# A change to a kernel

A Trainium2 kernel in Tile. Each change is traced through the code before it is run; then its result is given, and at the end why.

## The inputs

From the reference program:

~~~python
D_MODEL = 1024
BATCH = 1
SEQ = 128
DEPTH = 2
DEC_BATCH = 1
DEC_SEQ = 1024
PAST_LEN = 256
F32 = jnp.float32
GRID_W = 64
N_HEADS = 8
N_KV = 2
HEAD_DIM = 64
Q_GROUP = N_HEADS // N_KV
ATT_WIDTH = N_HEADS * HEAD_DIM
KV_WIDTH = N_KV * HEAD_DIM
ROPE_AXIS_DIM = HEAD_DIM // 2
ROPE_THETA = 10000.0
Q_BLOCK = 128
SC_WIDTH = D_MODEL - ATT_WIDTH
CONV_WIDTH = 3
C_HEADS = 8
C_DK = D_MODEL // C_HEADS
C_DV = D_MODEL // C_HEADS
C_WIDTH = C_HEADS * C_DK
CHUNK = 32
D_FF = 2816
N_ATTN_LAYERS = (DEPTH + 1) // 2
N_REC_LAYERS = DEPTH // 2
EVEN_IN_WIDTH = ATT_WIDTH + 2 * KV_WIDTH + 3 * SC_WIDTH
EVEN_SPLITS = (ATT_WIDTH, ATT_WIDTH + KV_WIDTH, ATT_WIDTH + 2 * KV_WIDTH,
               ATT_WIDTH + 2 * KV_WIDTH + SC_WIDTH, ATT_WIDTH + 2 * KV_WIDTH + 2 * SC_WIDTH)
ALPHA = (2 * DEPTH) ** 0.25
BETA = (8 * DEPTH) ** -0.25
EPS = 1e-6
kernel_name = 'hybrid_diffusion_prefix_trunk_step'
_drawn_inputs = setup_inputs
def setup_inputs(seed: int = 0) -> dict:
    key = jax.random.key(seed)
    ks = jax.random.split(key, 25)
    def nrm(idx, shape, scale):
        return jax.random.normal(ks[idx], shape, F32) * scale
    d_in = D_MODEL ** -0.5
    return {
        'x_prompt': nrm(0, (BATCH, SEQ, D_MODEL), 1.0),
        'x_sample': nrm(1, (DEC_BATCH, DEC_SEQ, D_MODEL), 1.0),
        'cache_k': nrm(2, (DEC_BATCH, N_ATTN_LAYERS, PAST_LEN, N_KV, HEAD_DIM), 1.0),
        'cache_v': nrm(3, (DEC_BATCH, N_ATTN_LAYERS, PAST_LEN, N_KV, HEAD_DIM), 1.0),
        'state_hgrn': nrm(4, (DEC_BATCH, N_REC_LAYERS, 2, C_HEADS, C_DK, C_DV), 0.5),
        'c': nrm(5, (DEC_BATCH, D_MODEL), 1.0),
        'c_ctx': nrm(6, (D_MODEL,), 1.0),
        'w_mod': nrm(7, (DEPTH, D_MODEL, 6 * D_MODEL), 0.5 * d_in),
        'b_mod': nrm(8, (DEPTH, 6 * D_MODEL), 0.02),
        'ln1_g': 1.0 + nrm(9, (DEPTH, D_MODEL), 0.02),
        'ln1_b': nrm(10, (DEPTH, D_MODEL), 0.02),
        'ln2_g': 1.0 + nrm(11, (DEPTH, D_MODEL), 0.02),
        'ln2_b': nrm(12, (DEPTH, D_MODEL), 0.02),
        'attn_w_in': nrm(13, (N_ATTN_LAYERS, D_MODEL, EVEN_IN_WIDTH), d_in),
        'attn_q_gain': 1.0 + nrm(14, (N_ATTN_LAYERS, HEAD_DIM), 0.02),
        'attn_k_gain': 1.0 + nrm(15, (N_ATTN_LAYERS, HEAD_DIM), 0.02),
        'sconv_w': nrm(16, (N_ATTN_LAYERS, CONV_WIDTH, SC_WIDTH), CONV_WIDTH ** -0.5),
        'attn_w_out': nrm(17, (N_ATTN_LAYERS, ATT_WIDTH + SC_WIDTH, D_MODEL), (ATT_WIDTH + SC_WIDTH) ** -0.5 * BETA),
        'hgrn_w_in': nrm(18, (N_REC_LAYERS, D_MODEL, 5 * C_WIDTH), d_in),
        'hgrn_lb_logits': nrm(19, (DEPTH, 2, C_WIDTH), 0.5),
        'hgrn_norm_g': 1.0 + nrm(20, (N_REC_LAYERS, C_DV), 0.02),
        'hgrn_w_out': nrm(21, (N_REC_LAYERS, C_WIDTH, D_MODEL), C_WIDTH ** -0.5 * BETA),
        'ffn_w_up': nrm(22, (DEPTH, D_MODEL, 2 * D_FF), d_in),
        'ffn_conv_w': nrm(23, (DEPTH, CONV_WIDTH, 2 * D_FF), CONV_WIDTH ** -0.5),
        'ffn_w_down': nrm(24, (DEPTH, D_FF, D_MODEL), D_FF ** -0.5 * BETA),
    }
def setup_inputs(seed=0):
    import zlib
    import numpy as np
    out = dict(_drawn_inputs(seed))
    spreads = {}
    factors = {'cache_k': 8.0,
     'cache_v': 8.0,
     'state_hgrn': 8.0,
     'attn_q_gain': 8.0,
     'attn_k_gain': 9.023,
     'hgrn_norm_g': 48.764}
    for name, (base, spread) in spreads.items():
        noise = np.random.default_rng([zlib.crc32(name.encode()), seed]).standard_normal(out[name].shape)
        drawn = base * np.exp(spread * noise) if base else spread * noise
        out[name] = jnp.asarray(drawn.astype(out[name].dtype))
    for name, factor in factors.items():
        out[name] = (out[name] * factor).astype(out[name].dtype)
    return out
~~~

## The kernel

This version passes the check below. Parts that the changes do not touch are left out, as marked.

~~~python
from contextlib import ExitStack
import numpy as np
import concourse.bass as bass
import concourse.tile as tile
from concourse import mybir
from concourse.masks import make_identity
F32 = mybir.dt.float32
F32R = mybir.dt.float32r
U8 = mybir.dt.uint8
I32 = mybir.dt.int32
AF = mybir.ActivationFunctionType
ALU = mybir.AluOpType
ET = mybir.EngineType
AX = mybir.AxisListType
PSUM = bass.MemoryType.PSUM
P = 128
D = 1024
KT = 8
NT = 9
NTOK = 1152
# ... lines 21 to 27 left out
PW = 1160
IW = 388
OW = 386
# ... lines 31 to 39 left out
    [(1, 384, 386, 384)],
    [(1, 768, 770, 384)],
]
FGROUPS = [[0, 1], [2, 3, 4, 5], [6, 7, 8, 9], [10, 11, 12, 13], [14, 15, 16, 17], [18, 19, 20, 21]]
def r32(ap):
    return ap.bitcast(F32)
def oidx(t):
# ... lines 47 to 54 stand in the diff
    def __init__(self, halves):
        self.halves = halves
    def ks(self, k, kk, c0, n):
        return self.halves[k // 4][:, k % 4:k % 4 + kk, c0:c0 + n]
    def k(self, k, c0, n):
        return self.halves[k // 4][:, k % 4, c0:c0 + n]
def build(tc, ins, outs, consts):
    nc = tc.nc
    ctx = ExitStack()
    mm = nc.tensor.matmul
    cst = ctx.enter_context(tc.tile_pool(name="cst", reuse_waits="tile", bufs=1))
    wp = ctx.enter_context(tc.tile_pool(name="wp", reuse_waits="tile", bufs=1))
    hp = ctx.enter_context(tc.tile_pool(name="hp", reuse_waits="tile", bufs=1))
    def mm3(ps, l, r, start, stop):
        mm(ps, l[0], r[0], start=start, stop=False)
        mm(ps, l[0], r[1], start=False, stop=False)
        mm(ps, l[1], r[0], start=False, stop=stop)
    def wload(src, a, b):
# ... lines 73 to 77 left out
        nc.scalar.activation(hi[:, :n], raw[:, :n], AF.Copy)
# ... lines 79 to 81 left out
    def wcols(w, c0, n=P):
        return w[:, c0:c0 + n].rearrange("(k p) f -> p k f", p=P)
    def zero_pads(t, cols=((0, 1), (129, 130), (1154, PW))):
        for a, b in cols:
            nc.vector.tensor_copy(t[:, :, a:b], zt[:, 0:1].unsqueeze(1).to_broadcast([P, 4, b - a]))
    ident = cst.tile([P, P], F32, name="ident")
    make_identity(nc, ident)
    zt = cst.tile([P, 1], F32, name="zt")
    nc.vector.memset(zt, 0.0)
    mhalf = cst.tile([P, 8], F32, name="mhalf")
    nc.vector.memset(mhalf, -0.5)
    colA = cst.tile([P, P], F32, name="colA")
    colB = cst.tile([P, P], F32, name="colB")
    colL = cst.tile([P, 64], F32, name="colL")
    fcw = cst.tile([P, 264], F32, name="fcw")
    sil = cst.tile([P, 2, KT], F32, name="sil")
    mods = cst.tile([P, 2, 2, 48], F32, name="mods")
    s1 = cst.tile([P, 2, KT], F32, name="s1")
    hgb = cst.tile([P, 2, 2, 2, 2, KT], F32, name="hgb")
    lbc = cst.tile([P, 2, 16], F32, name="lbc")
    def mod_col(l, cond, j, k):
        return mods[:, l, cond, j * KT + k:j * KT + k + 1]
    def mod_chunk(l, f0, psp, tag):
        wm = ins["w_mod"][l].rearrange("(k p) f -> p k f", p=P)
        acc = accp.tile([P, 2, 512], F32, tag="macc", name="macc")
        for kk in range(0, KT, 2):
            raw = accp.tile([P, 1024], F32, tag="mraw", bufs=mbufs, name="mraw")
            nc.sync.dma_start(raw.rearrange("p (a b) -> p a b", b=512), wm[:, kk:kk + 2, f0:f0 + 512])
            for k in (kk, kk + 1):
                r = raw[:, (k - kk) * 512:(k - kk + 1) * 512]
                for cond in range(2):
                    if k == 0:
                        nc.vector.tensor_scalar(acc[:, cond, :], r, sil[:, cond, k:k + 1], None, op0=ALU.mult)
                    else:
                        nc.vector.scalar_tensor_tensor(acc[:, cond, :], r, sil[:, cond, k:k + 1],
                                                       acc[:, cond, :], op0=ALU.mult, op1=ALU.add)
        def finish():
            c0 = f0 // P
            for cond in range(2):
                ps = psp.tile([P, 512], F32, tag=tag, name="mps")
                for f in range(4):
                    nc.tensor.transpose(ps[:, f * P:(f + 1) * P], acc[:, cond, f * P:(f + 1) * P], ident)
                m = mods[:, l, cond, c0:c0 + 4]
                nc.vector.tensor_reduce(m, ps.rearrange("p (f k) -> p f k", k=P), axis=AX.X, op=ALU.add)
                nc.vector.tensor_tensor(m, m, colA[:, l * 48 + c0:l * 48 + c0 + 4], op=ALU.add)
        pending.append(finish)
    pending = []
    def mod_finish():
        while pending:
            pending.pop(0)()
    def new_h(padded=True):
        hT = tuple(Halves([hp.tile([P, 4, PW], F32R, tag=f"h{q}{a}", name=f"h{q}{a}") for a in range(2)])
                   for q in range(2))
        if padded:
            for t in hT:
                for half in t.halves:
                    zero_pads(half)
        return hT
    def ln_scales(l, i):
# ... lines 141 to 143 left out
        for cond in range(2):
            o = hgb[:, l, i, cond]
            nc.vector.tensor_scalar(o[:, 1, :], mods[:, m, cond, (j + 1) * KT:(j + 2) * KT], 1.0, None, op0=ALU.add)
            nc.vector.tensor_tensor(o[:, 0, :], o[:, 1, :], g, op=ALU.mult)
            nc.vector.tensor_tensor(o[:, 1, :], o[:, 1, :], b, op=ALU.mult)
            nc.vector.tensor_tensor(o[:, 1, :], o[:, 1, :], mods[:, m, cond, j * KT:(j + 1) * KT], op=ALU.add)
    def ln_group(c, y, l, i, tbank, bank, xn_tile, small, tmp=None, hT=None, segs=None, resid=None, final=None):
        xns = ln_stats(c, y, tbank, xn_tile, small, resid, final)
        if final is None:
            ln_out(c, y, l, i, xns, bank, tmp, hT, segs)
    def ln_stats(c, y, tbank, xn_tile, small, resid=None, final=None):
        xns = []
        for t in range(3 * c, 3 * c + 3):
            xn = xn_tile(t)
            st = small.tile([P, 2, 6], F32, tag="bst", bufs=3, name="bst")
            mv = small.tile([P, 4], F32, tag="bmv", bufs=3, name="bmv")
            rr = resid(t) if resid is not None else None
            srcs = [None, None]
            for hf in range(2):
                ps = tbank()
                for k in range(4):
                    nc.tensor.transpose(ps[:, k * P:(k + 1) * P], y[:, 4 * hf + k, t * P:(t + 1) * P], ident)
                half = xn[:, hf * 512:(hf + 1) * 512]
                if rr is not None:
                    nc.vector.scalar_tensor_tensor(half, rr[:, hf * 512:(hf + 1) * 512], ALPHA, ps,
                                                   op0=ALU.mult, op1=ALU.add)
                    srcs[hf] = half
                else:
                    srcs[hf] = ps
                nc.vector.bn_stats(st[:, hf, :], srcs[hf])
# ... lines 174 to 178 left out
            if rr is not None:
                srcs = [xn]
            w = D // len(srcs)
            for a, src in enumerate(srcs):
                nc.scalar.activation(xn[:, a * w:(a + 1) * w], src, AF.Identity, bias=mv[:, 3:4], scale=mv[:, 2:3])
            if final is None:
# ... lines 185 to 195 stand in the diff
            t2 = tmp()[:, :768].rearrange("p (a b) -> p a b", b=384)
            for k in (k0, k0 + 1):
                ps = bank()
                for q in range(3):
                    nc.tensor.transpose(ps[:, q * P:(q + 1) * P], xns[q][:, k * P:(k + 1) * P], ident)
# ... lines 201 to 212 stand in the diff
            off = 0
            for cond, h0, n in segs:
                hi = hT[0].ks(k0, 2, h0, n)
                lo = hT[1].ks(k0, 2, h0, n)
                nc.scalar.activation(hi, t2[:, :, off:off + n], AF.Copy)
                nc.gpsimd.tensor_tensor(lo, t2[:, :, off:off + n], r32(hi), op=ALU.subtract)
                off += n
# ... lines 220 to 222 left out
    hT = new_h()
    def bank(name):
        return pd.tile([P, 512], F32, tag="d", name=name)
    with ExitStack() as st:
        pd = st.enter_context(tc.tile_pool(name="pdS", reuse_waits="tile", bufs=5, space=PSUM))
        sp = st.enter_context(tc.tile_pool(name="sp", reuse_waits="tile", bufs=1))
# ... lines 229 to 238 left out
        ps = bank("psA")
        nc.tensor.transpose(ps[:, 0:P], rA, ident)
        nc.vector.tensor_copy(colA, ps[:, 0:P])
        nc.scalar.activation(sil.rearrange("p c k -> p (c k)"), ps[:, 96:112], AF.Silu)
        sel = sp.tile([4, 2], F32, name="sel")
        nc.vector.tensor_tensor(sel, ident[0:4, 0:2], ident[0:4, 2:4], op=ALU.add)
# ... lines 245 to 248 left out
        def load_x(q):
            cols = slice(q * 256, (q + 1) * 256)
            xq.append(sp.tile([P, NT, 256], F32, tag="xq", bufs=3, name="xq"))
            nc.sync.dma_start(xq[q][:, 1:, :], ins["x_sample"][0].rearrange("(t p) d -> p t d", p=P)[:, :, cols])
            nc.sync.dma_start(xq[q][:, 0, :], ins["x_prompt"][0][:, cols])
        psk = pu.tile([P, 3, 512], F32, tag="u", name="psu")
        wm = ins["w_mod"][0].rearrange("(k p) (j f) -> p k j f", p=P, j=6)
        def modulation(b):
            parts = []
            for a in range(2):
# ... lines 259 to 264 left out
                nc.scalar.activation(hi, r3, AF.Copy)
                nc.vector.tensor_tensor(lo, r3, r32(hi), op=ALU.subtract)
                parts.append((hi, lo))
            psr = bank("psr")
            for a in range(2):
                for k in range(4):
                    for n, part in enumerate(parts[a]):
                        mm(psr[0:4, 0:256], cs[:, 4 * a + k, :], part[:, k, :], start=a + k + n == 0,
                           stop=a * k * n == 3)
            row = sp.tile([4, 256], F32, tag="row", bufs=2, name="row")
            nc.scalar.activation(row, psr[0:4, 0:256], AF.Copy)
            psm = psr[:, 256:260]
            for j in range(2):
                mm(psm[:, 2 * j:2 * j + 2], row[:, j * P:(j + 1) * P], sel, start=True, stop=True)
            for j in range(2):
                m = mods[:, 0, :, j * KT + b]
                nc.vector.tensor_tensor(m, psm[:, 2 * j:2 * j + 2], colA[:, j * KT + b:j * KT + b + 1]
                                        .to_broadcast([P, 2]), op=ALU.add)
            nc.vector.tensor_scalar(s1[:, :, b], mods[:, 0, :, KT + b], 1.0, None, op0=ALU.add)
        def modulate(b):
            ht = sp.tile([P, NTOK], F32, tag="ht", bufs=2, name="ht")
            for c in (2, 1, 0):
                ps = bank("psx")
                for q in range(3):
                    nc.tensor.transpose(ps[:, q * P:(q + 1) * P], xq[b // 2][:, 3 * c + q, b % 2 * P:(b % 2 + 1) * P],
                                        ident)
# ... lines 291 to 316 left out
        ps = bank("psB")
# ... lines 318 to 320 left out
        ps = bank("psC")
# ... lines 322 to 348 left out
        ps = pu.tile([P, 3, 512], F32, tag="u", name="psu")
# ... lines 350 to 355 left out
    with ExitStack() as st:
        wk = st.enter_context(tc.tile_pool(name="wk", reuse_waits="tile", bufs=1))
# ... lines 358 to 395 left out
        for j in (4, 5, 0, 1, 2, 3):
# ... lines 397 to 403 left out
            for c in (2, 1, 0):
# ... lines 405 to 411 left out
                t0, n, off = (1, 2, P) if c == 0 else (3 * c, 3, 0)
# ... lines 413 to 426 left out
                nc.vector.tensor_reduce(ss[:, :6], sq.rearrange("p (g d) -> p g d", d=HD),
                                        axis=AX.X, op=ALU.add)
                nc.vector.tensor_scalar(ss[:, :6], ss[:, :6], 1.0 / HD, EPS, op0=ALU.mult, op1=ALU.add)
                nc.gpsimd.tensor_tensor(ss[:, :6], ss[:, :6], mhalf[:, :6], op=ALU.pow)
                nc.vector.tensor_tensor(qn.rearrange("p (g d) -> p g d", d=HD),
                                        qn.rearrange("p (g d) -> p g d", d=HD),
                                        ss[:, :6].unsqueeze(2).to_broadcast([P, 6, HD]), op=ALU.mult)
                g = gains[:, 1 if j == 4 else 0].rearrange("p a b -> p (a b)")
                nc.vector.tensor_tensor(qn.rearrange("p (t d) -> p t d", d=P),
                                        qn.rearrange("p (t d) -> p t d", d=P),
                                        g.unsqueeze(1).to_broadcast([P, 3, P]), op=ALU.mult)
                t1 = work([P, 384], "t1")
                t2 = work([P, 384], "t2")
                nc.vector.tensor_tensor(t1[:, :m], qn[:, off:off + m],
                                        ctab[:, t0 - 1:t0 - 1 + n, :].rearrange("p t d -> p (t d)"), op=ALU.mult)
                x4 = qn[:, off:off + m].rearrange("p (g s d) -> p g s d", s=2, d=16)
                s4 = stab[:, t0 - 1:t0 - 1 + n, :].rearrange("p t d -> p (t d)").rearrange(
                    "p (g s d) -> p g s d", s=2, d=16)
                o4 = t2[:, :m].rearrange("p (g s d) -> p g s d", s=2, d=16)
                for s in range(2):
                    nc.gpsimd.tensor_tensor(o4[:, :, s, :], x4[:, :, 1 - s, :], s4[:, :, s, :], op=ALU.mult)
                if j == 4:
                    nc.vector.tensor_tensor(kn[:, t0:t0 + n, :], t1[:, :m].rearrange("p (t d) -> p t d", d=P),
                                            t2[:, :m].rearrange("p (t d) -> p t d", d=P), op=ALU.add)
                    if c == 0:
                        nc.sync.dma_start(outs[2][0, 0].rearrange("t h d -> t (h d)"), qn[:, 0:P])
                        nc.scalar.activation(kn[:, 0, :], qn[:, 0:P], AF.Copy)
# ... lines 454 to 456 left out
                else:
                    dst = qtok[:, :, j * P:(j + 1) * P]
                    if c == 0:
                        nc.scalar.activation(dst[:, 0, :], qn[:, 0:P], AF.Copy)
                    nc.vector.tensor_tensor(dst[:, t0:t0 + n, :], t1[:, :m].rearrange("p (t d) -> p t d", d=P),
                                            t2[:, :m].rearrange("p (t d) -> p t d", d=P), op=ALU.add)
    sp_ = ap.enter_context(tc.tile_pool(name="scp", reuse_waits="tile", bufs=1))
    sc32 = sp_.tile([P, 4, SW], F32, name="sc32")
    with ExitStack() as st:
        wk = st.enter_context(tc.tile_pool(name="wkc", reuse_waits="tile", bufs=1))
# ... lines 467 to 469 left out
        for j in range(4):
# ... lines 471 to 473 left out
            nc.scalar.activation(cg, ps[:, :, :IW], AF.Copy)
# ... lines 475 to 479 left out
            yv = wk.tile([P, 3, OW], F32, tag="cg", bufs=2, name="yv")
            nc.scalar.activation(yv, pr[:, :, 1:1 + OW], AF.Copy, scale=cw[1])
            nc.vector.scalar_tensor_tensor(yv, pr[:, :, 0:OW], cw[0], yv, op0=ALU.mult, op1=ALU.add)
            nc.vector.scalar_tensor_tensor(yv, pr[:, :, 2:2 + OW], cw[2], yv, op0=ALU.mult, op1=ALU.add)
# ... lines 484 to 487 left out
            nc.vector.tensor_tensor(sc32[:, j, :].rearrange("p (a b) -> p a b", b=OW), ps[:, :, :OW], yv,
# ... lines 489 to 492 left out
    with ExitStack() as st:
        at = st.enter_context(tc.tile_pool(name="at", reuse_waits="tile", bufs=1))
        pB = st.enter_context(tc.tile_pool(name="pB", reuse_waits="tile", bufs=8, space=PSUM))
        def bank(name):
            return pB.tile([P, 512], F32, tag="b", name=name)
        for t in rhsa:
            zero_pads(t, ((128, 129), (1153, SW)))
        I2 = at.tile([P, HD], F32, name="I2")
        nc.vector.tensor_tensor(I2, ident[:, 0:HD], ident[:, HD:P], op=ALU.add)
        pslot = [pmem[q][:, a * 1280:(a + 1) * 1280] for a in range(3) for q in range(2)]
        pslot += [at.tile([P, 1280], F32, name=f"pslot{a}") for a in range(2)]
        turn = {"p": 0, "kt": 0}
# ... lines 505 to 511 stand in the diff
            later.setdefault(i, []).append(f)
        def prep_q(t, i):
            qs = wp.tile([P, 1024], F32, tag="wraw", bufs=2, name="qs").rearrange(
                "p (h a d) -> p h a d", a=2, d=HD)
            qr = at.tile([P, 512], F32R, tag="qr", bufs=1, name="qr")
            nc.gpsimd.tensor_scalar(qr, qtok[:, t, :], -0.125, 0.0, op0=ALU.mult, op1=ALU.add)
            q3 = qtok[:, t, :].rearrange("p (h d) -> p h d", d=HD)
# ... lines 519 to 524 left out
            def half(a):
                pt = bank("ppq")
                for h in range(4):
                    nc.tensor.transpose(pt[:, h * P:(h + 1) * P], qf[:, (4 * a + h) * P:(4 * a + h + 1) * P], ident)
                nc.scalar.activation(qsts[t][:, 4 * a:4 * a + 4, :], pt.rearrange("p (a b) -> p a b", b=P), AF.Copy)
# ... lines 530 to 533 left out
        def part(ps, h, kv, k0, n):
            for v in range(2):
                mm(ps, h, kst[:, 2 * kv + v, k0:k0 + n], start=v == 0, stop=v == 1)
        def piece(g, n):
            t, kv = groups[g]
            qst, rs, h0 = qsts[t], rss[t], 4 * kv
            S = bank("S")
            if n == 0:
                if t == 0:
                    pp = at.tile([P, 512], F32, tag="pp", bufs=2, name="pp")
                    Pss[g] = [pp[:, hh * P:(hh + 1) * P] for hh in range(4)]
# ... lines 545 to 547 left out
            if t == 0:
                for hh in range(4):
                    part(S[:, hh * P:(hh + 1) * P], qst[:, h0 + hh, :], kv, 1280, P)
                mx = at.tile([P, 4], F32, tag="mx0", bufs=2, name="mx0")
                def after():
                    nc.vector.tensor_reduce(mx, S.rearrange("p (a b) -> p a b", b=P), axis=AX.X, op=ALU.min)
                    def ex():
                        for hh in range(4):
                            nc.scalar.activation(Pss[g][hh], S[:, hh * P:(hh + 1) * P], AF.Exp, bias=mx[:, hh:hh + 1],
                                                 scale=-1.0, accum_out=rs[:, h0 + hh, 0:1])
# ... lines 558 to 565 left out
            ha = 2 * pair
            if m == 2:
                for b in range(2):
                    part(S[:, 256 * b:256 * b + 256], qst[:, h0 + ha + b, :], kv, 1024, 256)
            else:
                part(S, qst[:, h0 + ha + m // 3, :], kv, 512 * (m % 3 % 2) if m < 2 else 512 * (m - 3), 512)
            def after():
                if m == 2:
                    nc.vector.tensor_reduce(mx[:, 4:6], S.rearrange("p (a b) -> p a b", b=256), axis=AX.X, op=ALU.min)
                else:
                    q = m if m < 2 else m - 1
                    nc.vector.tensor_reduce(mx[:, q:q + 1], S, axis=AX.X, op=ALU.min)
# ... lines 578 to 580 left out
                hh = ha + b
                nc.vector.scalar_tensor_tensor(mx[:, 6 + b:7 + b], mx[:, 2 * b:2 * b + 1], mx[:, 2 * b + 1:2 * b + 2],
                                               mx[:, 4 + b:5 + b], op0=ALU.min, op1=ALU.min)
                Pt = Pss[g][hh]
                def ex(S_, c0, n_, d0, col):
                    nc.scalar.activation(Pt[:, d0:d0 + n_], S_[:, c0:c0 + n_], AF.Exp, bias=mx[:, 6 + b:7 + b],
                                         scale=-1.0, accum_out=rs[:, h0 + hh, col:col + 1])
# ... lines 588 to 590 left out
        def flip(i):
            g, kt = steps[i]
            pt = bank("ppp")
            for hh in range(4):
                nc.tensor.transpose(pt[:, hh * P:(hh + 1) * P], Pss[g][hh][:, kt * P:(kt + 1) * P], ident)
            pts[i] = pt
        def high(i):
# ... lines 598 to 601 left out
            if i % 5 == 5 - 1:
                p32 = wp.tile([P, 1024], F32, tag="wraw", bufs=2, name="p32")[:, :512]
                nc.scalar.activation(p32, pts.pop(i), AF.Copy)
                nc.gpsimd.tensor_scalar(PT[:, 0, :], p32, 1.0, 0.0, op0=ALU.mult, op1=ALU.add)
                nc.gpsimd.tensor_tensor(PT[:, 1, :], p32, r32(PT[:, 0, :]), op=ALU.subtract)
            else:
                nc.scalar.activation(PT[:, 0, :], pts[i], AF.Copy)
# ... lines 609 to 612 left out
        def values(i, now):
# ... lines 614 to 616 left out
            if kt == 0:
                pos[g] = bank("po")
            PT, po = PTs.pop(i), pos[g]
            vk = vst[:, kt if t else 10, kv].rearrange("p a d -> p (a d)")
            mm(po, vk, PT[:, 0, :], start=kt == 0, stop=False)
            mm(po, vk, PT[:, 1, :], start=False, stop=kt == nk - 1)
            if kt == nk - 1:
                finish(g, now)
        def finish(g, i):
# ... lines 626 to 630 left out
            def f0():
                nc.scalar.activation(osb, pos.pop(g), AF.Copy)
                if t:
                    nc.vector.tensor_reduce(rv, rs, axis=AX.X, op=ALU.add)
                    nc.vector.reciprocal(rv, rv)
                else:
                    nc.vector.reciprocal(rv.unsqueeze(2), rs[:, :, 0:1])
            def f1():
                pt = box["f"] = bank("ppf")
                for hh in range(4):
                    mm(pt[:, hh * HD:(hh + 1) * HD], osb[:, hh * P:(hh + 1) * P], I2, start=True, stop=True)
            def f2():
                nc.vector.tensor_tensor(atts[t][:, kv * 256:(kv + 1) * 256].rearrange("p (h d) -> p h d", d=HD),
                                        box["f"][:, 0:256].rearrange("p (h d) -> p h d", d=HD),
                                        rv.unsqueeze(2).to_broadcast([P, 4, HD]), op=ALU.mult)
            def f3():
                pt = box["a"] = bank("ppa")
                for a in range(4):
                    nc.tensor.transpose(pt[:, a * P:(a + 1) * P], atts[t][:, a * P:(a + 1) * P], ident)
            def f4():
                o = oidx(t)
                p3 = box["a"].rearrange("p (a b) -> p a b", b=P)
                nc.scalar.activation(rhsa[0][:, :, o:o + P], p3, AF.Copy)
# ... lines 654 to 664 stand in the diff
                        prep_q(groups[pieces[q][0]][0], i - 1 if q else i - 2)
                if 0 <= i < total:
                    flip(i)
                if exps:
                    exps.pop(0)()
                if 0 <= i - 1 < total:
                    low(i - 1)
                if 0 <= i - PVL < total:
                    values(i - PVL, i)
                if 0 <= i < total:
# ... lines 675 to 679 left out
                after = piece(*pieces[p]) if 0 <= p < total else None
        rhsb = [hp.tile([P, 4, PW], F32R, tag=f"h{q}1", name=f"rb{q}") for q in range(2)]
        for a, b in ((768, SW), (384, 768), (0, 384)):
            for j in range(4):
                hi = rhsb[0][:, j, a:b]
                nc.scalar.activation(hi, sc32[:, j, a:b], AF.Copy)
# ... lines 686 to 691 left out
    with ExitStack() as st:
        wk = st.enter_context(tc.tile_pool(name="wk3", reuse_waits="tile", bufs=1))
# ... lines 694 to 697 left out
        hT = rhsA
        def resid(t):
            xx = wk.tile([P, D], F32, tag="xx", bufs=3, name="xr")
# ... lines 701 to 704 left out
        for c in (2, 1, 0):
# ... lines 706 to 709 left out
            for d in range(KT):
# ... lines 711 to 715 left out
                for cond, a, y0, m in DEV[c]:
                    nc.scalar.activation(y[:, d, y0:y0 + m], ps[:, a - o0:a - o0 + m], AF.Copy,
                                         scale=mod_col(0, cond, 2, d))
            if c == 0:
                for t in hT:
                    for half in t.halves:
                        zero_pads(half)
            def bank():
# ... lines 724 to 726 left out
            ln_group(c, y, 0, 0, lambda: pt_.tile([P, 512], F32, tag="t", name="psl"), bank, lambda t: wk.tile([P, D], F32, tag="xn", bufs=6, name="xn"), wk,
                     lambda: wk.tile([P, 768], F32, tag="ht", bufs=3, name="ht"), hT, hsegs(c, True), resid)
    def ffn(l, hT, mod_list, tail):
        with ExitStack() as st:
            fp = st.enter_context(tc.tile_pool(name=f"fp{l}", reuse_waits="tile", bufs=1))
# ... lines 732 to 774 left out
            for gi, grp in enumerate(FGROUPS):
# ... lines 776 to 804 left out
                else:
                    su.close()
                    pl = st.enter_context(tc.tile_pool(name=f"plF{l}", reuse_waits="tile", bufs=6 if l else 4, space=PSUM))
                    def bank():
# ... lines 809 to 818 left out
    def tail0(c, fp, bank, cvt):
# ... lines 820 to 823 left out
        def tmp():
# ... lines 825 to 829 left out
    state = {}
    ffn(0, hT, mod_todo + [(1, f0) for f0 in range(0, 6144, 512)], tail0)
    hT = state["h"]
    with ExitStack() as st:
        gp = st.enter_context(tc.tile_pool(name="gp", reuse_waits="tile", bufs=1))
# ... lines 835 to 841 left out
        m32 = gp.tile([P, 4 * SW], I32, tag="X", name="m32")[:, :7 * P].rearrange("p (a b) -> p a b", b=P)
# ... lines 843 to 865 left out
        def wtile(name):
            return gp.tile([P, 384], F32, tag="w", bufs=8, name=name)
# ... lines 868 to 876 left out
        class Head:
# ... lines 878 to 910 left out
            def begin(self):
                self.X = gp.tile([P, 4, NTOK], F32, tag="X", name="X")
# ... lines 913 to 917 left out
            def arrays(self, c):
                X, fb, q, cols = self.X, self.fb, self.q.pop(c), colsof(c)
# ... lines 920 to 930 left out
            def level(self, lv, c):
                X, cols = self.X, colsof(c)
                hh = 1 << lv
# ... lines 934 to 939 left out
                for q3 in range(3):
                    c0 = c * 384 + q3 * P
# ... lines 942 to 944 left out
                for half, arrs in ((0, slice(0, 2)), (1, slice(2, 4))):
                    x = X[:, arrs, cols].rearrange("p a (n s r) -> p a n s r", s=2, r=hh)[:, :, :, half, :]
                    eng = nc.vector if half else nc.gpsimd
                    eng.tensor_tensor(x, x, t4[:, :, :, 1 - half].unsqueeze(3).to_broadcast([P, 2, nb, hh]),
# ... lines 949 to 955 left out
                nc.vector.copy_predicated(self.sT[:, 3 * c:3 * c + 3, :],
                                          masks[:, lv:lv + 1, :].to_broadcast([P, 3, P]), t3(ps[:, :384]))
            def state_at(self, dr, t):
                if t == (8 if dr else 1):
                    return self.S0[:, dr, :]
                return self.X[:, KBB if dr else KBF, t * P:(t + 1) * P]
            def flip(self, dr, c):
                pt = pmt()
                for q3 in range(3):
                    t = 3 * c + q3
                    nc.tensor.transpose(pt[:, q3 * P:(q3 + 1) * P],
                                        self.X[:, KBB if dr else KBF, t * P:(t + 1) * P], ident)
                kb = wtile("kb")
                nc.scalar.activation(kb, pt[:, :384], AF.Copy)
                return kb
            def states(self, dr, c, kb):
                pt = pst()
                for q3 in range(3):
                    mm(pt[:, q3 * P:(q3 + 1) * P], kb[:, q3 * P:(q3 + 1) * P], self.V[:, 3 * c + q3, :],
                       start=True, stop=True)
                for q3 in (range(2, -1, -1) if dr else range(3)):
                    t = 3 * c + q3
                    d = pt[:, q3 * P:(q3 + 1) * P]
                    if t == 0:
                        ns = gp.tile([P, P], F32, tag="ns", bufs=2, name="ns")
                        nc.scalar.activation(ns, d, AF.Copy)
# ... lines 982 to 985 left out
            def output(self, c):
                po = pst()
                X = self.X
                for q3 in range(3):
                    t = 3 * c + q3
                    cols = slice(t * P, (t + 1) * P)
                    o = po[:, q3 * P:(q3 + 1) * P]
                    mm(o, self.sT[:, t, :], self.V[:, t, :], start=True, stop=t == 0)
                    if t:
                        mm(o, X[:, QAB, cols], self.state_at(1, t), start=False, stop=False)
                        mm(o, X[:, QAF, cols], self.state_at(0, t), start=False, stop=True)
                sq = wtile("sq")
                ss = gp.tile([P, 4], F32, tag="ss", bufs=2, name="ss")
                nc.scalar.activation(sq, po[:, :384], AF.Square)
                nc.vector.tensor_reduce(ss[:, :3], t3(sq), axis=AX.X, op=ALU.add)
                nc.vector.tensor_scalar(ss[:, :3], ss[:, :3], 1.0 / P, EPS, op0=ALU.mult, op1=ALU.add)
                nc.gpsimd.tensor_tensor(ss[:, :3], ss[:, :3], mhalf[:, 0:3], op=ALU.pow)
                self.on = wtile("on")
                nc.vector.tensor_tensor(t3(self.on), t3(po[:, :384]),
                                        ss[:, :3].unsqueeze(2).to_broadcast([P, 3, P]), op=ALU.mult)
                return self.on
            def gated(self, c, on):
                oT = pmt()
                for q3 in range(3):
                    nc.tensor.transpose(oT[:, q3 * P:(q3 + 1) * P], on[:, q3 * P:(q3 + 1) * P], ident)
                og = wtile("og")
# ... lines 1012 to 1014 left out
                nc.scalar.activation(hi, og, AF.Copy)
                nc.vector.tensor_tensor(lo, og, r32(hi), op=ALU.subtract)
                self.oh[c] = (hi, lo)
            def project(self, c):
                wo, oh = self.wo, self.oh.pop(c)
                def step(d):
# ... lines 1021 to 1026 stand in the diff
                                                       op0=ALU.mult, op1=ALU.add)
                return [(seq.index(self.h), lambda d=d: step(d)) for d in range(KT)]
        soon = []
        heads = [Head(h) for h in range(8)]
        def pi(h):
            return (1024 + h * P, heads[h].ev_i)
        def pg(h):
# ... lines 1034 to 1047 left out
        def ahead(n):
            while at["loaded"] < min(n, len(seq)):
                e = seq[at["loaded"]]
                if isinstance(e, int):
                    heads[e].wo = wload(w_out[e * P:(e + 1) * P, :].unsqueeze(1), 1, D)
# ... lines 1053 to 1068 left out
        def fill(n):
            for _ in range(n):
                at["turn"] += 1
                if ops and at["turn"] % 3 == 0:
                    ops.pop(0)[1]()
                elif at["n"] <= at["last"]:
                    next(todo, None)
                elif ops:
                    ops.pop(0)[1]()
# ... lines 1078 to 1085 left out
        xs = gp.tile([P, 4, NTOK], F32, tag="X", name="X")
        hts = [gp.tile([P, NTOK], F32, tag=tag, name=tag)[:, :768] for tag in ("sT", "sg")]
        def bank(n):
            ring["b"] += 1
            if ring["b"] % 2 == n:
# ... lines 1091 to 1093 left out
        def tmp():
            ring["h"] += 1
            return hts[ring["h"] % 2]
        ring = {"b": 0, "h": 0}
        x0 = None
        for n, (c, a) in enumerate((c, a) for c in (2, 1, 0) for a in range(3)):
            if n == FIRST[0]:
# ... lines 1101 to 1107 stand in the diff
        heads[0].begin()
        for c in (2, 1, 0):
            chunk(w, heads[0].ev_f(1), c)
        with tc.manual_schedule(engines={ET.PE}):
            for h in range(8):
                hd = heads[h]
                if h:
                    hd.begin()
                at["last"] = seq.index(pq(h + 1) if h < 7 else pg(7))
                for c in (2, 1, 0):
                    fill(FILL["arrays"])
                    hd.arrays(c)
                if h:
                    ops += heads[h - 1].project(0)
# ... lines 1122 to 1128 stand in the diff
                k02 = hd.flip(0, 0), hd.flip(1, 2)
                fill(FILL["state"])
                k11 = hd.flip(0, 1), hd.flip(1, 1)
                fill(FILL["state"])
                hd.states(0, 0, k02[0])
                hd.states(1, 2, k02[1])
                fill(FILL["state"])
                k20 = hd.flip(0, 2), hd.flip(1, 0)
                fill(FILL["state"])
                hd.states(0, 1, k11[0])
                hd.states(1, 1, k11[1])
                fill(FILL["state"])
# ... lines 1141 to 1149 left out
                fill(FILL["out"])
                o1 = hd.output(1)
                fill(FILL["out"])
                hd.gated(2, o2)
                ahead(seq.index(h) + 1)
                fill(FILL["out"])
# ... lines 1156 to 1158 left out
                fill(FILL["out"])
                ops += hd.project(1)
                fill(FILL["out"])
# ... lines 1162 to 1169 left out
        wk = st.enter_context(tc.tile_pool(name="wk4", reuse_waits="tile", bufs=1))
        state["h"] = new_h()
        ln_scales(1, 0)
        turn = {"t": 0, "b": 0, "x": 0, "ht": 0}
        xs, hts = [], []
        def ring(key, tiles):
            turn[key] += 1
            return tiles[turn[key] % len(tiles)]()
        def stats(c):
            def xn(t):
                turn["x"] += 1
                if 3 < turn["x"] < 8:
                    return xs[0][:, turn["x"] - 4, :D]
                return wk.tile([P, D], F32, tag="xn", bufs=3, name="xn")
# ... lines 1184 to 1190 stand in the diff
            return pm.tile([P, 512], F32, tag="m", name="psl")
        def psc_bank():
            return psc.tile([P, 512], F32, tag="s", name="psl")
        def pout_bank():
            return pout.tile([P, 512], F32, tag="o", name="psl")
        def run(steps):
# ... lines 1197 to 1207 left out
        xs.append(gp.tile([P, 4, NTOK], F32, tag="X", name="X"))
        for tag in ("V", "sT"):
            t = gp.tile([P, NT, P], F32, tag=tag, name=tag).rearrange("p a b -> p (a b)")[:, :768]
            hts.append(lambda t=t: t)
        hts.append(lambda: wk.tile([P, 768], F32, tag="ht", bufs=1, name="ht"))
# ... lines 1213 to 1219 left out
    def tail1(c, fp, bank, cvt):
        if c == 2:
            for n, name in enumerate(("ln2_g", "ln2_b")):
                state[n] = fp.tile([P, D], F32, name=f"fin{n}")
                nc.sync.dma_start(state[n], ins[name][1].partition_broadcast(P))
        def dst(t):
            return outs[0][0] if t == 0 else outs[1][0, (t - 1) * P:t * P, :]
        ln_group(c, y, 1, 1, bank, bank, lambda t: cvt("xn")[:, :D], fp, final=(state[0], state[1], dst))
    ffn(1, state["h"], [], tail1)
    ctx.close()
def _tables():
# ... lines 1231 to 1234 left out
    ang = np.concatenate([row[:, None] * inv, col[:, None] * inv], axis=-1).astype(np.float32)
    c, s = np.cos(ang), np.sin(ang)
    ct = np.concatenate([c[:, :16], c[:, :16], c[:, 16:], c[:, 16:]], axis=-1)
    stb = np.concatenate([-s[:, :16], s[:, :16], -s[:, 16:], s[:, 16:]], axis=-1)
    def lay(a):
        a = np.concatenate([a, a], axis=-1).reshape(8, 128, 128).transpose(1, 0, 2)
# ... lines 1241 to 1243 left out
    m = np.stack([(x >> lv) == 1 for lv in range(7)], axis=1).astype(np.int32)
# ... lines 1245 to 1250 left out
def kernel(**inputs):
# ... lines 1252 to 1254 left out
    arrays, ins, outs, consts = {}, {}, [], {}
    for name in _INS:
        a = np.ascontiguousarray(inputs[name])
        arrays[f"in_{name}_dram"] = a
        ins[name] = nc.dram_tensor(f"in_{name}_dram", a.shape, mybir.dt.from_np(a.dtype), kind="ExternalInput").ap()
    for name, a in _tables().items():
        arrays[f"const_{name}_dram"] = a
        consts[name] = nc.dram_tensor(f"const_{name}_dram", a.shape, mybir.dt.from_np(a.dtype),
                                      kind="ExternalInput").ap()
    for i, (shape, dtype) in enumerate(_OUTS):
        dt = mybir.dt.from_np(np.dtype(dtype))
        outs.append(nc.dram_tensor(f"out_{i}_dram", shape, dt, kind="ExternalOutput").ap())
# ... lines 1267 to 1270 left out
~~~

## The check

Each version is built for the chip and then run in the instruction-level simulator with its race detector on. The run must end, and the outputs must be finite and agree with the reference within bounds. A version can fail by a data race, a semaphore race, a deadlock, NaN or inf, wrong values, a read of memory that it has not written, or a refusal by the build. The simulator fills memory that was never written with NaN and refuses most reads of bytes that still belong to an earlier tile. Tile gives a tile its slot at its first write; tiles of one tag take their slots in the order in which the code first writes them, while other ready work may be reordered; a deadlock over slots is found when the kernel is built.

## Change 1, to the kernel above

~~~diff
--- before.py
+++ after.py
@@ -47,8 +47,11 @@
     return 0 if t == 0 else 129 + 128 * (t - 1)
 def hsegs(c, padded):
     return [(cond, h0 if padded else y0, n) for cond, y0, h0, n in GSEG[c]]
-FILL = {"arrays": 2, "level": 3, "state": 4, "out": 6}
+FILL = {"arrays": 2, "level": 3, "state": 2, "out": 4}
 FIRST = [1, 3]
+YV = ()
+HA = ()
+PA = (1, 4, 7)
 WHOLE = [slice(0, 3)]
 EACH = [slice(2, 3), slice(1, 2), slice(0, 1)]
 class Halves:
@@ -185,11 +188,13 @@
                 xns.append(xn)
             else:
                 g, b, dst = final
-                nc.vector.tensor_tensor(xn, xn, g, op=ALU.mult)
-                nc.gpsimd.tensor_tensor(xn, xn, b, op=ALU.add)
-                nc.sync.dma_start(dst(t), xn)
+                for hf in range(2) if c == 0 else [None]:
+                    cols = slice(0, D) if hf is None else slice(hf * 512, (hf + 1) * 512)
+                    nc.vector.tensor_tensor(xn[:, cols], xn[:, cols], g[:, cols], op=ALU.mult)
+                    (nc.vector if hf else nc.gpsimd).tensor_tensor(xn[:, cols], xn[:, cols], b[:, cols], op=ALU.add)
+                    nc.sync.dma_start(dst(t)[:, cols], xn[:, cols])
         return xns
-    def ln_out(c, y, l, i, xns, bank, tmp, hT, segs, share=False):
+    def ln_out(c, y, l, i, xns, bank, tmp, hT, segs, yv=(), ha=()):
         gc = (0 if i == 0 else 32) + l * KT
         bc = gc + 16
         for k0 in range(0, KT, 2):
@@ -201,12 +206,17 @@
                 off = 0
                 for cond, h0, n in segs:
                     o = hgb[:, l, i, cond]
-                    nc.vector.tensor_scalar(t2[:, k - k0, off:off + n], ps[:, off:off + n], o[:, 0, k:k + 1],
-                                            o[:, 1, k:k + 1], op0=ALU.mult, op1=ALU.add)
+                    hh = t2[:, k - k0, off:off + n]
+                    if k in ha:
+                        nc.scalar.activation(hh, ps[:, off:off + n], AF.Identity, bias=o[:, 1, k:k + 1],
+                                             scale=o[:, 0, k:k + 1])
+                    else:
+                        nc.vector.tensor_scalar(hh, ps[:, off:off + n], o[:, 0, k:k + 1], o[:, 1, k:k + 1],
+                                                op0=ALU.mult, op1=ALU.add)
                     off += n
                 yy = y[:, k, c * 384:(c + 1) * 384]
                 yb, yg = colL[:, bc + k:bc + k + 1], colL[:, gc + k:gc + k + 1]
-                if share and k % 2:
+                if k in yv:
                     nc.vector.tensor_scalar(yy, ps[:, 0:384], yg, yb, op0=ALU.mult, op1=ALU.add)
                 else:
                     nc.scalar.activation(yy, ps[:, 0:384], AF.Identity, bias=yb, scale=yg)
@@ -505,7 +515,7 @@
         groups = [(t, kv) for t in (8, 7, 6, 5, 4, 3, 0, 2, 1) for kv in range(2)]
         pieces = [(g, n) for g, (t, kv) in enumerate(groups) for n in range(10 if t else 1)]
         steps = pieces
-        LEAD = 15
+        LEAD = 16
         qsts, rss, atts, Pss, pos, PTs, pts = {}, {}, {}, {}, {}, {}, {}
         exps, later = [], {}
         def at_step(i, f):
@@ -654,11 +664,11 @@
                 nc.vector.tensor_tensor(rhsa[1][:, :, o:o + P], p3, r32(rhsa[0][:, :, o:o + P]), op=ALU.subtract)
             for n, f in enumerate((f0, f1, f2) + ((f3, f4) if kv else ())):
                 at_step(i + n, f)
-        with tc.manual_schedule(engines={ET.PE, ET.Activation, ET.DVE}):
+        with tc.manual_schedule(engines={ET.PE, ET.Activation}):
             after = None
-            PVL = 3
+            PVL = 4
             total = len(steps)
-            for i in range(-LEAD - 3, total + 8):
+            for i in range(-LEAD - 3, total + PVL + 5):
                 p = i + LEAD
                 for q in ([0] if i == -LEAD - 3 else [p + 4] if i > -LEAD - 3 else []):
                     if 0 <= q < total and pieces[q][1] == 0 and groups[pieces[q][0]][1] == 0:
@@ -1021,6 +1031,13 @@
                     ps = pout.tile([P, 512], F32, tag="o", name="pso")
                     mm3(ps[:, :384], (wo[0][:, 0, d * P:(d + 1) * P], wo[1][:, 0, d * P:(d + 1) * P]), oh, True, True)
                     segs = [(0, 0, 128), (1, 128, 256)] if c == 0 else [(1, 0, 384)]
+                    if self.h == 7 and d in PA:
+                        pc = wtile("pc")
+                        for cond, a, m in segs:
+                            nc.scalar.activation(pc[:, a:a + m], ps[:, a:a + m], AF.Copy, scale=mod_col(1, cond, 2, d))
+                        yy = y[:, d, c * 384:(c + 1) * 384]
+                        nc.gpsimd.tensor_tensor(yy, yy, pc, op=ALU.add)
+                        return
                     for cond, a, m in segs:
                         yy = y[:, d, c * 384 + a:c * 384 + a + m]
                         nc.vector.scalar_tensor_tensor(yy, ps[:, a:a + m], mod_col(1, cond, 2, d), yy,
@@ -1101,7 +1118,7 @@
                 x0 = ln_stats(0, y, lambda: bank(0), lambda t: xs[:, t, :D], gp)
             if n == FIRST[1]:
                 ln_out(0, y, 0, 1, x0, lambda: pout.tile([P, 512], F32, tag="o", name="psl"), tmp, hT,
-                       hsegs(0, False), True)
+                       hsegs(0, False), (1, 3, 5, 7))
             chunk(*w0[a], c)
         settle()
         w = load(pf(0, 1)[0])
@@ -1122,7 +1139,7 @@
                 for lv in range(7):
                     for c in (2, 1, 0):
                         hd.level(lv, c)
-                        fill(FILL["level"])
+                        fill(FILL["level"] if 0 < h < 7 else 2)
                 if h:
                     upto(pi(h))
                 settle()
@@ -1184,7 +1201,7 @@
             return ln_stats(c, y, lambda: ring("t", [pp_bank, pm_bank]), xn, wk)
         def out(c, xns):
             ln_out(c, y, 1, 0, xns, lambda: ring("b", [psc_bank, pout_bank] if c else [pout_bank]),
-                   lambda: ring("ht", hts), state["h"], hsegs(c, True), True)
+                   lambda: ring("ht", hts), state["h"], hsegs(c, True), YV, HA)
         def pp_bank():
             return pp.tile([P, 512], F32, tag="p", name="psl")
         def pm_bank():
~~~

### Trace

1. The diff in order.
 - FILL "state" 4→2 and "out" 6→4; new YV, HA = (), PA = (1, 4, 7).
 - `ln_stats` final branch: for c == 0, gain, bias and store run in two halves of 512 columns.
 - `ln_out`: `share` becomes the k lists `yv` and `ha`.
 - LEAD 15→16 and PVL 3→4; DVE leaves `manual_schedule`; the loop bound becomes total + PVL + 5.
 - Head 7 `project` at d in PA: new `pc` tile (tag "w", 8 slots), ACT copy from PSUM, GpSimd add into `y`.
 - Callers pass (1, 3, 5, 7) and YV, HA. Level fill is 2 for h = 0 and 7.

2. FILL: could less filling leave work undone? `fill(n)` only advances `next(todo, None)` or pops `ops`; it writes nothing itself. Level trips at h = 0 and 7 go from 63 to 42. For h ≥ 1, `upto(pi(h))` and `settle()` follow the levels and precede the flips. The bodies of `upto` and `settle`, and the catch-up at the end of a head, are left out. What is visible is that the amounts are tuning values with explicit catch-up calls. No printed line needs a particular count.

3. Final halves: does every column get gain, bias and store once? For c = 0, hf = 0 gives 0:512 and hf = 1 gives 512:1024. For c = 1 or 2 the list `[None]` gives 0:1024. The engine test `nc.vector if hf else nc.gpsimd` picks GpSimd for None and 0, DVE for 1. `xn`, `g`, `b` are SBUF tiles, so GpSimd is legal. `dst(t)[:, cols]` slices a [128, 1024] DRAM view, matching `xn[:, cols]`. The store depends on its own half's add, which Tile tracks. All 1024 columns are covered.

4. `ln_out`: at k = 0..7, `k in (1, 3, 5, 7)` equals the old `share and k % 2` at the first caller. At the second, YV = () sends every `yy` to ACT Identity with per-partition scale `yg` and bias `yb`, the branch even k already used. HA is empty, so the new ACT branch for `hh` is never traced. A call through `ln_group` passes no lists, and the old default False had the same meaning. The arithmetic is unchanged.

5. `pc`: who writes it before the add? For c = 0 the segments are (0, 128) and (128, 256), which cover 0:384; otherwise (0, 384). The add reads exactly `pc` [P, 384], all written. GpSimd touches `yy` and `pc`, both SBUF; ACT alone reads PSUM, as the Trainium skill's PSUM page demands by giving GpSimd no PSUM access. The result `y + scale·ps` is what the replaced instruction computed. `return` leaves only that d's step. DVE and GpSimd updates of one `y` chunk are ordered as tracked tile accesses.

6. Could `pc` make a slot cycle on tag "w"? Where PE is in manual order, a project matmul waiting for `pout`, whose reader waits for a "w" slot, could block a transpose that would free that slot. An `on` tile is held from `output` to its `gated`. Between them stand a few fills of 4. One project contributes three `pc` tiles, d = 1, 4, 7. If fills popped head 7's steps, two full fills (8 ops) would pass three or four `pc`, beside a neighbour's "w" tiles such as `sq`, `on` and `og`, to be set against eight slots. For `kb` tiles of head 7, ops pending are head 6's, and `self.h == 7` excludes `pc`. The exact tail lines are left out; the printed ones give no cycle.

7. The loop bound: the last `values` is at i = total − 1 + 4 = total + 3. `finish` posts f0..f4 at i up to total + 7. The range ends at total + 7 inclusive, so the last f4 falls inside it. At the start, i = −19 gives p = −3, and `prep_q(…)` for q = 0 runs there as before, since it too is written with LEAD.

8. LEAD 16: can an Exp of group g + 2 overwrite a probability slot before group g is flipped? `pslot` holds 3·2 + 2 = 8 fixed tiles, four heads per group, so slots repeat after two groups if taken in turn. Group g flips at i = 10g .. 10g + 9. Head 0 of g + 2 has its scores after m = 2, at p = 10g + 22, that is i = 10g + 6. `piece` is the last statement; if `after` runs in the next trip following `values`, it queues at 10g + 7 and the first Exp pops at 10g + 8. `flip(i)` precedes the pop. With LEAD 15 the pop fell at 10g + 9, after the last flip.

9. So flip 10g + 9, kt = 9, now comes after that first pop. It reads columns 1152:1280. `ex(S_, c0, n_, d0, col)` writes one segment from d0, 512 or 256 long. If the queue holds segments in order, the 10g + 8 pop writes 0:512, kt 0..3, already flipped; the next pop, at 10g + 9, comes after the last flip. If the first pop covered 1024:1280, flip 9 would read new data. The queueing lines are left out. The parameterised segment call and one pop per trip suit segment-wise order. This stays an open risk.

10. PVL 4: is `PT` held long enough? In a trip `values(i − 4)` is printed before the part that calls `high`, so four PT pairs are live when the next is made, against three before. The slot count is in left-out lines. `po` still opens at kt = 0 and closes at f0, one per group; the bank count is unchanged by the lag. S banks depend on pieces and pops, whose relative spacing is unchanged.

11. `rs` lifetime: f0 for a tile ending at piece 119 comes at i = 123, p = 139; it was p = 137. The following t = 0 and t = 2 tiles begin their Exps near p = 126 in either version, so the depth needed there is unchanged; the one after starts at p = 142, its Exps near 146, after 139.

12. Removing DVE from the manual set: Tile may reorder ready DVE work but keeps the tracked dependences and the first-write order of a tag. ACT and PE keep code order. No wait goes away.

13. Ranking: the riskiest new access is the early Exp into a shared `pslot`, closed by `flip(i)` before the pop if segments run from d0 = 0; then PT depth; then "w" slots. None becomes a failure on printed lines, so a pass is forecast, with wrong values or deadlock as the remaining risk.

Verdict before the run: it passes the check (chance of passing: 75 in 100).

### Result

The version passed the check.

## Why change 1 passed

A near version read memory that it had not written, or went out of bounds:

~~~text
RuntimeError: Attempt to read data for sbuf tensor ra0_2879 (id: 308) accessed memory that's potentially conflicting with
  - h00_87 (line 139, 
~~~

From that version to this one (the hunks that bear on the fault; 6 others are left out):

~~~diff
--- before.py
+++ after.py
@@ -668,7 +667,7 @@
         with tc.manual_schedule(engines={ET.PE, ET.Activation}):
             after = None
-            PVL = 5
+            PVL = 4
             total = len(steps)
-            for i in range(-LEAD - 3, total + 8):
+            for i in range(-LEAD - 3, total + PVL + 5):
                 p = i + LEAD
                 for q in ([0] if i == -LEAD - 3 else [p + 4] if i > -LEAD - 3 else []):
~~~

The deciding place is the tail of the attention loop. `values(i - PVL, i)` for the last step runs at i = total − 1 + PVL, and `finish` posts f0 to f4 by `at_step(i + n, f)`, so the last f4 falls at total + 3 + PVL. The passing version has PVL = 4: f4 is due at total + 7, and `range(-LEAD - 3, total + PVL + 5)` reaches total + 8.

The near version had PVL = 5 with `total + 8`. Its f4 for the last group, t = 1 and kv = 1, was due at total + 8, while the last trip was total + 7. That f4 holds `nc.scalar.activation(rhsa[0][:, :, o:o + P], p3, AF.Copy)` with o = oidx(1) = 129, so those columns of the attention output were never written. The message fits: a read of `ra0` met bytes that still belong to `h00`, made by `new_h`. That `ra0` is `rhsa[0]` and the columns are 129 to 256 is likely, since neither the allocation nor the offset is printed.

The deciding rule, that every posted step needs a trip, comes from the code; the refusal comes from the check. The old PVL = 3 put f4 at total + 6, inside `total + 8`.

The trace in hindsight. Step 7 decided it by computing the last posted f4. Its "The range ends at total + 7 inclusive" is false: total + PVL + 5 is total + 9, so the last trip is total + 8, and f4 at total + 7 has one to spare. Step 6's "three or four `pc`" is false: eight consecutive ops of projects in d order contain exactly three of d = 1, 4, 7. Step 13 named the `pslot` Exp as riskiest, while the near version broke in the place step 7 covers. Step 10's "four PT pairs are live when the next is made" is one too many by its own order: `values(i − 4)` has then popped its pair, so three are live, and four only with the new one (two and three at PVL = 3). Steps 2, 6, 8, 9 and 10 rested on left-out lines or estimates. The pass settles, for the simulator, the doubts on `pslot` order, PT depth and "w" slots; the chip was not run.

To carry over. When a change raises the lag of a stage in a software-pipelined loop, recompute the trip of the last deferred step it posts and compare it with the last trip of the range.
